# Inverse root-mean-square in the row norms and head norms: ScalarE Ln and Exp replaced by ScalarE Sqrt and VectorE reciprocal

A Trainium2 kernel in raw Bass, reviewed for correctness before it was run.

## The reference

~~~python
import jax
import jax.numpy as jnp
from jax import lax
import numpy as np
D_MODEL = 1024
BATCH = 1
SEQ = 1024
DEPTH = 2
D_FF = 4 * D_MODEL
N_EVEN = (DEPTH + 1) // 2
N_ODD = DEPTH // 2
NORM_EPS = 1e-6
NEG_INF = -1e30
RET_HEADS = 4
RET_DK = D_MODEL // 8
RET_DV = D_MODEL // 8
RET_CHUNK = 128
ROPE_BASE = 10000.0
SWA_HEADS = 8
SWA_KV_HEADS = 2
SWA_HD = D_MODEL // 16
WINDOW = 128
GLA_HEADS = 4
GLA_DK = D_MODEL // (2 * GLA_HEADS)
GLA_DV = D_MODEL // GLA_HEADS
GLA_RANK = 16
GLA_TAU = 16.0
GLA_CHUNK = 64
EV_SPLITS = (RET_HEADS * RET_DK, RET_HEADS * RET_DK, RET_HEADS * RET_DV, RET_HEADS * RET_DV,
             SWA_HEADS * SWA_HD, SWA_KV_HEADS * SWA_HD, SWA_KV_HEADS * SWA_HD)
EV_IN = sum(EV_SPLITS)
EV_MIX = RET_HEADS * RET_DV + SWA_HEADS * SWA_HD
OD_SPLITS = (GLA_HEADS * GLA_DK, GLA_HEADS * GLA_DK, GLA_HEADS * GLA_DV, GLA_HEADS * GLA_DV, GLA_RANK)
OD_IN = sum(OD_SPLITS)
OD_MIX = GLA_HEADS * GLA_DV
kernel_name = 'hybrid_retention_swa_gla_block'
def split_cols(z, sizes):
    idx = np.cumsum(sizes)[:-1].tolist()
    return jnp.split(z, idx, axis=-1)
def rms_norm(x, g):
    xf = x.astype(jnp.float32)
    y = xf * lax.rsqrt(jnp.mean(xf * xf, axis=-1, keepdims=True) + NORM_EPS)
    return (y * g.astype(jnp.float32)).astype(x.dtype)
def head_rms_norm(o, g):
    H, d = o.shape[-2], o.shape[-1]
    y = o * lax.rsqrt(jnp.mean(o * o, axis=-1, keepdims=True) + NORM_EPS)
    return y * g.astype(jnp.float32).reshape(H, d)
def rotary(x, pos):
    half = x.shape[-1] // 2
    inv = ROPE_BASE ** (-jnp.arange(half, dtype=jnp.float32) / half)
    ang = pos.astype(jnp.float32)[:, None] * inv[None, :]
    cos = jnp.cos(ang)[None, :, None, :]
    sin = jnp.sin(ang)[None, :, None, :]
    xf = x.astype(jnp.float32)
    x1, x2 = xf[..., :half], xf[..., half:]
    return jnp.concatenate([x1 * cos - x2 * sin, x1 * sin + x2 * cos], axis=-1).astype(x.dtype)
def retention(q, k, v):
    B, T, H, dk = q.shape
    dv = v.shape[-1]
    C = RET_CHUNK
    N = T // C
    log_gamma = jnp.log1p(-(2.0 ** (-5.0 - jnp.arange(H, dtype=jnp.float32))))
    qf = q.astype(jnp.float32).reshape(B, N, C, H, dk)
    kf = k.astype(jnp.float32).reshape(B, N, C, H, dk) * (dk ** -0.5)
    vf = v.astype(jnp.float32).reshape(B, N, C, H, dv)
    idx = jnp.arange(C, dtype=jnp.float32)
    rel = idx[:, None] - idx[None, :]
    causal = rel >= 0
    decay = jnp.where(causal[None], jnp.exp(log_gamma[:, None, None] * jnp.where(causal, rel, 0.0)[None]), 0.0)
    scores = jnp.einsum('bnihd,bnjhd->bnhij', qf, kf) * decay[None, None]
    o_intra = jnp.einsum('bnhij,bnjhe->bnihe', scores, vf)
    k_dec = jnp.exp(log_gamma[None, :] * (C - 1 - idx)[:, None])
    kv = jnp.einsum('bnjhd,jh,bnjhe->nbhde', kf, k_dec, vf)
    chunk_decay = jnp.exp(log_gamma * C)[None, :, None, None]
    def step(s, kv_n):
        return chunk_decay * s + kv_n, s
    _, s_prev = lax.scan(step, jnp.zeros((B, H, dk, dv), jnp.float32), kv)
    q_dec = jnp.exp(log_gamma[None, :] * (idx + 1.0)[:, None])
    o_cross = jnp.einsum('bnihd,ih,nbhde->bnihe', qf, q_dec, s_prev)
    return (o_intra + o_cross).reshape(B, T, H, dv)
def swa_with_sinks(q, k, v, sinks):
    B, T, Hq, d = q.shape
    Hkv = k.shape[2]
    G = Hq // Hkv
    C = WINDOW
    N = T // C
    qb = q.astype(jnp.float32).reshape(B, N, C, Hkv, G, d) * (d ** -0.5)
    kb = k.astype(jnp.float32).reshape(B, N, C, Hkv, d)
    vb = v.astype(jnp.float32).reshape(B, N, C, Hkv, d)
    kk = jnp.concatenate([jnp.concatenate([jnp.zeros_like(kb[:, :1]), kb[:, :-1]], axis=1), kb], axis=2)
    vv = jnp.concatenate([jnp.concatenate([jnp.zeros_like(vb[:, :1]), vb[:, :-1]], axis=1), vb], axis=2)
    s = jnp.einsum('bnqhgd,bnkhd->bnhgqk', qb, kk)
    qpos = jnp.arange(C)[:, None] + C
    kpos = jnp.arange(2 * C)[None, :]
    diff = qpos - kpos
    allowed = (diff >= 0) & (diff < WINDOW)
    mask = allowed[None] & ((jnp.arange(N)[:, None, None] > 0) | (kpos[None] >= C))
    s = jnp.where(mask[None, :, None, None], s, NEG_INF)
    sink = sinks.astype(jnp.float32).reshape(Hkv, G)[None, None, :, :, None, None]
    m = jnp.maximum(jnp.max(s, axis=-1, keepdims=True), sink)
    p = jnp.exp(s - m)
    denom = jnp.sum(p, axis=-1, keepdims=True) + jnp.exp(sink - m)
    o = jnp.einsum('bnhgqk,bnkhd->bnqhgd', p / denom, vv)
    return o.reshape(B, T, Hq * d)
def gla(q, k, v, log_g):
    B, T, H, dk = q.shape
    dv = v.shape[-1]
    C = GLA_CHUNK
    N = T // C
    qf = q.astype(jnp.float32).reshape(B, N, C, H, dk) * (dk ** -0.5)
    kf = k.astype(jnp.float32).reshape(B, N, C, H, dk)
    vf = v.astype(jnp.float32).reshape(B, N, C, H, dv)
    b = jnp.cumsum(log_g.astype(jnp.float32).reshape(B, N, C, H, dk), axis=2)
    b_last = b[:, :, -1:]
    q_in = qf * jnp.exp(b)
    k_in = kf * jnp.exp(-b)
    causal = jnp.tril(jnp.ones((C, C), dtype=bool))
    a = jnp.where(causal, jnp.einsum('bnihd,bnjhd->bnhij', q_in, k_in), 0.0)
    o_intra = jnp.einsum('bnhij,bnjhe->bnihe', a, vf)
    kv = jnp.einsum('bnjhd,bnjhe->nbhde', kf * jnp.exp(b_last - b), vf)
    chunk_decay = jnp.moveaxis(jnp.exp(b_last[:, :, 0]), 1, 0)
    def step(s, inp):
        kv_n, dec_n = inp
        return dec_n[..., None] * s + kv_n, s
    _, s_prev = lax.scan(step, jnp.zeros((B, H, dk, dv), jnp.float32), (kv, chunk_decay))
    o_cross = jnp.einsum('bnihd,nbhde->bnihe', q_in, s_prev)
    return (o_intra + o_cross).reshape(B, T, H, dv)
def retention_swa_mixer(u, w_in, ret_norm_g, sinks, w_out, pos):
    B, T, _ = u.shape
    z = u @ w_in
    rq, rk, rv, rg, aq, ak, av = split_cols(z, EV_SPLITS)
    rq = rotary(rq.reshape(B, T, RET_HEADS, RET_DK), pos)
    rk = rotary(rk.reshape(B, T, RET_HEADS, RET_DK), pos)
    o_ret = retention(rq, rk, rv.reshape(B, T, RET_HEADS, RET_DV))
    o_ret = head_rms_norm(o_ret, ret_norm_g).reshape(B, T, RET_HEADS * RET_DV).astype(u.dtype) * jax.nn.silu(rg)
    o_att = swa_with_sinks(aq.reshape(B, T, SWA_HEADS, SWA_HD),
                           ak.reshape(B, T, SWA_KV_HEADS, SWA_HD),
                           av.reshape(B, T, SWA_KV_HEADS, SWA_HD), sinks).astype(u.dtype)
    return jnp.concatenate([o_ret, o_att], axis=-1) @ w_out
def gla_mixer(u, w_in, w_gate_up, gate_bias, norm_g, w_out):
    B, T, _ = u.shape
    z = u @ w_in
    q, k, v, r, a_low = split_cols(z, OD_SPLITS)
    log_g = jax.nn.log_sigmoid((a_low @ w_gate_up + gate_bias).astype(jnp.float32)) / GLA_TAU
    o = gla(q.reshape(B, T, GLA_HEADS, GLA_DK), k.reshape(B, T, GLA_HEADS, GLA_DK),
            v.reshape(B, T, GLA_HEADS, GLA_DV), log_g.reshape(B, T, GLA_HEADS, GLA_DK))
    o = head_rms_norm(o, norm_g).reshape(B, T, OD_MIX).astype(u.dtype) * jax.nn.silu(r)
    return o @ w_out
def sq_relu_mlp(u, w_up, w_down):
    return jnp.square(jax.nn.relu(u @ w_up)) @ w_down
def setup_inputs(seed: int = 0) -> dict:
    key = jax.random.key(seed)
    ks = jax.random.split(key, 14)
    f32 = jnp.float32
    def nrm(k, shape, fan_in):
        return jax.random.normal(k, shape, f32) * (fan_in ** -0.5)
    return {
        'x': jax.random.normal(ks[0], (BATCH, SEQ, D_MODEL), f32),
        'norm_g': 1.0 + 0.02 * jax.random.normal(ks[1], (DEPTH, 4, D_MODEL), f32),
        'w_up': nrm(ks[2], (DEPTH, D_MODEL, D_FF), D_MODEL),
        'w_down': nrm(ks[3], (DEPTH, D_FF, D_MODEL), D_FF),
        'ev_w_in': nrm(ks[4], (N_EVEN, D_MODEL, EV_IN), D_MODEL),
        'ev_ret_norm_g': 1.0 + 0.02 * jax.random.normal(ks[5], (N_EVEN, RET_HEADS * RET_DV), f32),
        'ev_sinks': 0.5 * jax.random.normal(ks[6], (N_EVEN, SWA_HEADS), f32),
        'ev_w_out': nrm(ks[7], (N_EVEN, EV_MIX, D_MODEL), EV_MIX),
        'od_w_in': nrm(ks[8], (N_ODD, D_MODEL, OD_IN), D_MODEL),
        'od_w_gate_up': nrm(ks[9], (N_ODD, GLA_RANK, GLA_HEADS * GLA_DK), GLA_RANK),
        'od_gate_bias': 0.1 * jax.random.normal(ks[10], (N_ODD, GLA_HEADS * GLA_DK), f32),
        'od_norm_g': 1.0 + 0.02 * jax.random.normal(ks[11], (N_ODD, OD_MIX), f32),
        'od_w_out': nrm(ks[12], (N_ODD, OD_MIX, D_MODEL), OD_MIX),
    }
def reference(x, norm_g, w_up, w_down, ev_w_in, ev_ret_norm_g, ev_sinks, ev_w_out,
              od_w_in, od_w_gate_up, od_gate_bias, od_norm_g, od_w_out):
    h = x
    pos = jnp.arange(x.shape[1], dtype=jnp.int32)
    for layer in range(DEPTH):
        i = layer // 2
        u = rms_norm(h, norm_g[layer, 0])
        if layer % 2 == 0:
            u = retention_swa_mixer(u, ev_w_in[i], ev_ret_norm_g[i], ev_sinks[i], ev_w_out[i], pos)
        else:
            u = gla_mixer(u, od_w_in[i], od_w_gate_up[i], od_gate_bias[i], od_norm_g[i], od_w_out[i])
        h = h + rms_norm(u, norm_g[layer, 1])
        u = sq_relu_mlp(rms_norm(h, norm_g[layer, 2]), w_up[layer], w_down[layer])
        h = h + rms_norm(u, norm_g[layer, 3])
    return h
_drawn_inputs = setup_inputs
def setup_inputs(seed=0):
    import zlib
    import numpy as np
    out = dict(_drawn_inputs(seed))
    spreads = {}
    factors = {'ev_ret_norm_g': 2.829, 'ev_sinks': 5.484, 'od_norm_g': 5.542}
    for name, (base, spread) in spreads.items():
        noise = np.random.default_rng([zlib.crc32(name.encode()), seed]).standard_normal(out[name].shape)
        drawn = base * np.exp(spread * noise) if base else spread * noise
        out[name] = jnp.asarray(drawn.astype(out[name].dtype))
    for name, factor in factors.items():
        out[name] = (out[name] * factor).astype(out[name].dtype)
    return out
~~~

## The kernel before

This version passed the check below.

Parts that the change does not touch are left out, as marked.

~~~python
from contextlib import ExitStack
import numpy as np
import concourse.bass as bass
from concourse import mybir
F32 = mybir.dt.float32
F32R = mybir.dt.float32r
ALU = mybir.AluOpType
ACT = mybir.ActivationFunctionType
AX = mybir.AxisListType
P = 128
D = 1024
SEQ = 1024
FF = 4 * D
NT = SEQ // P
KT = D // P
HALF = 512
EPS = 1e-6
KB = 1024
RH = 4
AH, AKV, AD = 8, 2, 64
AG = AH // AKV
GH, GDV, GC = 4, 256, 64
TAU = 16.0
FB = 2
NBLK = FF // (FB * P)
RING = 4
NORMS = 5
RET_DECAY = [float(np.exp(np.log1p(-(2.0 ** (-5.0 - h))) * P)) for h in range(RH)]
# ... lines 29 to 48 left out
def build(nc, io):
# ... lines 50 to 61 left out
    C = S + 28 * KB
    ident = at("ident", [P, P], C)
    g_pre = at("g_pre", [P, 4, KT], C + 512)
    ss_post = at("ss_post", [P, 32], C + 640)
    rs_post = at("rs_post", [P, 32], C + 768)
    ss_pre = at("ss_pre", [P, 32], C + 896)
    rs_pre = at("rs_pre", [P, 32], C + 1024)
    eps_col = at("eps_col", [P, 1], C + 1152)
    one_col = at("one_col", [P, 1], C + 1184)
    gate_bias = at("gate_bias", [P, GH], C + 1216)
# ... lines 72 to 90 left out
    X = A0 + 32 * KB
# ... lines 92 to 101 left out
    Z = X + 27 * KB
# ... lines 103 to 109 left out
    rden = at("rden", [P, 2 * NT, AG], Z + 1152)
    ss_head = at("ss_head", [P, NT, 4], Z + 1408)
    rs_head = at("rs_head", [P, NT, 4], Z + 1536)
    qin = at("qin", [P, GH, SEQ], A1)
    kin = at("kin", [P, GH, SEQ], A1 + 16 * KB)
# ... lines 115 to 129 left out
    ps = nc.alloc_psum_tensor("ps", [P, 8, HALF], F32)
    h_mid = [nc.dram_tensor(f"h_mid{n}", [SEQ, D], F32).ap() for n in range(3)]
    r_mid = nc.dram_tensor("r_mid", [SEQ, D], F32).ap()
# ... lines 133 to 136 left out
    def cols(w, c0):
        return w.rearrange("(k p) n -> p k n", p=P)[:, :, c0:c0 + P]
    def pair(w, j, c0):
        return w[2 * j * P:(2 * j + 2) * P, c0:c0 + HALF].rearrange("(k p) n -> p k n", p=P)
    def rows(w, f):
        return w[f * P:(f + 1) * P, :]
    ev, od = io["ev_w_in"][0], io["od_w_in"][0]
    RV, RG, AQ, AK, AV = 1024, 1536, 2048, 2560, 2688
    ev_cols = [P * n for n in range(8)] + [AQ + P * n for n in range(4)] + [AK, AV]
    ev_src = [cols(ev, c) for c in ev_cols] + [pair(ev, j, c) for c in (RV, RG) for j in range(4)]
    OD_IN = io["od_w_in"].shape[2]
    od_cols = [OD_IN - P] + [c + P * h for h in range(GH) for c in (0, 512)]
    od_src = [cols(od, c) for c in od_cols] + [pair(od, j, 1024 + HALF * c) for c in range(4) for j in range(4)]
    EV0 = 0
    OP0 = EV0 + len(ev_src)
    ML0 = OP0 + KT
    OD0 = ML0 + 2 * FF // P
    OP1 = OD0 + len(od_src)
    ML1 = OP1 + KT
    CHUNKS = ML1 + 2 * FF // P
    IPB = [EV0, OD0]
    OPB = [OP0, OP1]
    MLB = [ML0, ML1]
    ctx = ExitStack()
    def sem(name):
        return ctx.enter_context(nc.semaphore(name))
    with ctx:
        raw_in = [sem(f"raw_in{s}") for s in range(RING)]
        hi_done, lo_done, w_used = sem("hi_done"), sem("lo_done"), sem("w_used")
        const_in, tab_in, eps_set = sem("const_in"), sem("tab_in"), sem("eps_set")
        h_in = [sem(f"h_in{s}") for s in range(2)]
        h_out = [sem(f"h_out{s}") for s in range(2)]
        gpost_in = sem("gpost_in")
        ss_post_done, ln_post_done, rs_post_done = sem("ss_post_done"), sem("ln_post_done"), sem("rs_post_done")
        ss_pre_done, ln_pre_done, rs_pre_done = sem("ss_pre_done"), sem("ln_pre_done"), sem("rs_pre_done")
        yn_done, hn_done, xn_done = sem("yn_done"), sem("hn_done"), sem("xn_done")
        un_turned, uhi_done, ulo_done = sem("un_turned"), sem("uhi_done"), sem("ulo_done")
        proj_out, proj_taken, silu_done = sem("proj_out"), sem("proj_taken"), sem("silu_done")
        rope_in, rope_a_done, rope_b_done = sem("rope_in"), sem("rope_a_done"), sem("rope_b_done")
        y_zero, y_out, y_added = sem("y_zero"), sem("y_out"), sem("y_added")
        up_out, relu_done, sq_done, hhi_done, hlo_done = (sem(n) for n in (
            "up_out", "relu_done", "sq_done", "hhi_done", "hlo_done"))
        ssh_done, lnh_done, rsh_done = sem("ssh_done"), sem("lnh_done"), sem("rsh_done")
        mix_done, mix_turned, mhi_done, mlo_done = (sem(n) for n in ("mix_done", "mix_turned", "mhi_done", "mlo_done"))
        r_scored, r_kturned, r_masked, r_kdec, r_qdec, r_kv, r_state, r_o, r_ocopied = (sem(n) for n in (
            "r_scored", "r_kturned", "r_masked", "r_kdec", "r_qdec", "r_kv", "r_state", "r_o", "r_ocopied"))
        nsink_done, a_scored, a_masked, a_max, a_shift, a_esum, a_exp, a_esink, a_turned, a_pt, a_pv, a_den, a_rden, a_done = (
            sem(n) for n in ("nsink_done", "a_scored", "a_masked", "a_max", "a_shift", "a_esum", "a_exp", "a_esink",
                             "a_turned", "a_pt", "a_pv", "a_den", "a_rden", "a_done"))
        keep_set, gate_in, alow_done, gate_out, g_abs, g_e, g_ln, g_min, g_lg, g_b, g_eb, g_emb, g_dif, g_ekd, g_decs = (
            sem(n) for n in ("keep_set", "gate_in", "alow_done", "gate_out", "g_abs", "g_e", "g_ln", "g_min", "g_lg",
                             "g_b", "g_eb", "g_emb", "g_dif", "g_ekd", "g_decs"))
        kd_done, kd_turned, kd_taken = sem("kd_done"), sem("kd_turned"), sem("kd_taken")
        odg_in, rmul_done, r_stored = sem("odg_in"), sem("rmul_done"), [sem(f"r_stored{s}") for s in range(2)]
        gs_zero, c_out, c_masked, c_kv, c_s1, c_s2, c_o, c_ocopied = (sem(n) for n in (
            "gs_zero", "c_out", "c_masked", "c_kv", "c_s1", "c_s2", "c_o", "c_ocopied"))
        r_in = [sem(f"r_in{s}") for s in range(2)]
        block = ctx.enter_context(nc.Block())
        def banks(n_single, n_group, ring):
            seq = [e % ring for e in range(n_single)] + list(range(8)) * n_group
            before = [max([f for f in range(e) if seq[f] == b], default=-1) for e, b in enumerate(seq)]
            return seq, before
        EV_SINGLE, OD_SINGLE = 28, 18
        ev_bank, ev_before = banks(EV_SINGLE, 2, 8)
        od_bank, od_before = banks(OD_SINGLE, 4, 6)
        EV_OUTS, OD_OUTS = len(ev_bank), len(od_bank)
        Y_OP = [0, 64 + 16 * NBLK]
        Y_ML = [64, 128 + 16 * NBLK]
        Y_END = [None, Y_OP[0] + 64, Y_ML[0] + 16 * NBLK, Y_OP[1] + 64, Y_ML[1] + 16 * NBLK]
        EV_TAKEN = EV_OUTS - 8
        SILU = [8, 8 + 16]
        def released(n):
            for l in range(2):
                r, outs, single = n - IPB[l], [0, EV_OUTS][l], [14, 9][l]
                if 0 <= r < len([ev_src, od_src][l]):
                    if r < single:
# ... lines 213 to 340 left out
            for n in range(2):
                op_load(1, n)
            for q in range(NT):
                store_r(q)
            for n in range(2, RING):
                op_load(1, n)
            for q in range(NT, 2 * NT):
                store_r(q)
            sp.wait_ge(proj_out, EV_OUTS + OD_OUTS)
            sp.dma_start(gmask[:, :], io["t_gmask"]).then_inc(tab_in, 16)
            for s in range(2):
                sp.wait_ge(r_stored[s], 16 * NT)
            for t in range(NT):
                if t >= 2:
                    sp.wait_ge(mix_done, NT + t - 1)
                sp.dma_start(rload[:, t % 2, :], r_mid[t * P:(t + 1) * P, :]).then_inc(r_in[t % 2], 16)
            for n in range(RING, KT):
                op_load(1, n)
            pass_norm(3, lambda: [ml_load(1, n) for n in range(RING)])
            ml_loop(1)
            for n in range(RING + 4 * FB * ML_ROUNDS, 2 * FF // P):
                ml_load(1, n)
            pass_norm(4, lambda: None)
            for s in range(2):
                sp.wait_ge(h_out[s], 16 * 16)
        @block.scalar
        def _(act):
            def split_hi(n):
                s = n % RING
                act.wait_ge(raw_in[s], (n // RING + 1) * 16)
                if n >= RING:
                    act.wait_ge(*released(n - RING))
                nc.scalar.activation(w_hi[:, s, :], w_raw[:, s, :], ACT.Copy).then_inc(hi_done, 1)
            def rsqrt_mean(ss, rs, width, ready, count, ln_sem, rs_sem):
                act.wait_ge(ready, count)
                nc.scalar.activation(rs, ss, ACT.Ln, scale=1.0 / width, bias=eps_col[:, 0:1]).then_inc(ln_sem, 1)
                act.wait_ge(ln_sem, count)
                nc.scalar.activation(rs, rs, ACT.Exp, scale=-0.5).then_inc(rs_sem, 1)
            junk = ps[:, 0:2, :].rearrange("p a n -> p (a n)")
            def norm(j):
                for t in range(NT):
                    m = NT * j + t
                    if j >= 1:
                        c, n = m - 8, m - 7
                        act.wait_ge(y_added, Y_END[j] - 16 + 2 * t + 2)
                        nc.scalar.activation(junk, y[:, t, :], ACT.Square, accum_out=ss_post[:, c:c + 1]).then_inc(ss_post_done, 1)
                        rsqrt_mean(ss_post[:, c:c + 1], rs_post[:, c:c + 1], D, ss_post_done, n, ln_post_done, rs_post_done)
                        if j < NORMS - 1:
                            act.wait_ge(hn_done, n)
                    else:
                        act.wait_ge(h_in[m % 2], 16 * (m // 2 + 1))
                    if j < NORMS - 1:
                        nc.scalar.activation(junk, h_tile[:, m % 2, :], ACT.Square, accum_out=ss_pre[:, m:m + 1]).then_inc(ss_pre_done, 1)
                        rsqrt_mean(ss_pre[:, m:m + 1], rs_pre[:, m:m + 1], D, ss_pre_done, m + 1, ln_pre_done, rs_pre_done)
                if j == NORMS - 1:
                    return
                for half in range(2):
                    for k in range(KT):
                        q = 16 * j + 8 * half + k
                        act.wait_ge(un_turned, q + 1)
                        nc.scalar.activation(u_hi[:, k, half * HALF:(half + 1) * HALF], ps[:, 2 + k % 2, :], ACT.Identity,
                                             scale=g_pre[:, j, k:k + 1]).then_inc(uhi_done, 1)
            def out_product(n0):
                split_hi(n0 + 4)
                split_hi(n0 + 5)
            def head_norms(width, c):
                if c == 0:
                    act.wait_ge(ssh_done, NT)
                else:
                    act.wait_ge(ssh_done, 2 * NT)
                flat = "p t h -> p (t h)"
                nc.scalar.activation(rs_head[:, :, :].rearrange(flat), ss_head[:, :, :].rearrange(flat), ACT.Ln, scale=1.0 / width,
                                     bias=eps_col[:, 0:1]).then_inc(lnh_done, 1)
                act.wait_ge(lnh_done, c + 1)
                nc.scalar.activation(rs_head[:, :, :].rearrange(flat), rs_head[:, :, :].rearrange(flat), ACT.Exp, scale=-0.5).then_inc(rsh_done, 1)
            def turn_mix(l):
                for t in range(NT):
                    act.wait_ge(mix_turned, NT * l + t + 1)
                    b = 2 * (t % 2)
                    nc.scalar.activation(mixT_hi[:, :, t * P:(t + 1) * P],
                                         ps[:, b:b + 2, :].rearrange("p a (k n) -> p (a k) n", n=P), ACT.Copy).then_inc(mhi_done, 1)
            def even_projection():
                for n in range(len(ev_src)):
                    if n == len(ev_src) - 1:
                        for t in range(NT):
                            e = EV_TAKEN + t
                            act.wait_ge(proj_out, e + 1)
                            nc.scalar.activation(rgate[:, t, :], ps[:, ev_bank[e], :], ACT.Silu).then_inc(silu_done, 1)
                    split_hi(EV0 + n + RING)
            def even_mixer():
                act.wait_ge(tab_in, 8 * 16)
                for c in range(NT):
                    act.wait_ge(r_o, c + 1)
                    nc.scalar.activation(mix[:, c, 0:HALF], ps[:, 2, :], ACT.Copy).then_inc(r_ocopied, 1)
                    act.wait_ge(r_ocopied, c + 1)
                    for h in range(RH):
                        part = ps[:, 2, h * P:(h + 1) * P]
                        ins = nc.scalar.activation(part, part, ACT.Square, accum_out=ss_head[:, c, h:h + 1])
                    ins.then_inc(ssh_done, 1)
                    for g in range(AKV):
                        a = AKV * c + g
                        k0 = P if c == 0 else 0
                        act.wait_ge(a_shift, a + 1)
                        if a:
                            act.wait_ge(a_turned, a)
                        for j in range(AG):
                            ins = nc.scalar.activation(aexp[:, j, k0:2 * P], asc[:, j, k0:2 * P], ACT.Exp, bias=nshift[:, a, j:j + 1],
                                                       accum_out=rsum[:, a, j:j + 1])
                        ins.then_inc(a_exp, 1)
                        act.wait_ge(a_esum, a + 1)
                        nc.scalar.activation(esink[:, a, :], esink[:, a, :], ACT.Exp).then_inc(a_esink, 1)
                        act.wait_ge(a_turned, a + 1)
                        if a:
# ... lines 454 to 481 left out
            def split_hi_in_loop(n, i):
                s = n % RING
                act.wait_ge(raw_in[s], i * (16 * 4 * FB // RING) + 16 * (n // RING + 1))
                used, count = released(n - RING)
                act.wait_ge(used, i * (32 if used is y_out else 8) + count)
                nc.scalar.activation(w_hi[:, s, :], w_raw[:, s, :], ACT.Copy).then_inc(hi_done, 1)
            def mlp(l):
# ... lines 489 to 522 left out
            def gate(h):
                row = ps[:, 6:8, :].rearrange("p a n -> p (a n)")
                act.wait_ge(gate_out, h + 1)
                if h >= 1:
                    act.wait_ge(proj_taken, EV_TAKEN + 2 + 4 * h)
                nc.scalar.activation(gt1[:, :], row, ACT.Abs, bias=gate_bias[:, h:h + 1]).then_inc(g_abs, 1)
                act.wait_ge(g_abs, h + 1)
                nc.scalar.activation(gt1[:, :], gt1[:, :], ACT.Exp, scale=-1.0).then_inc(g_e, 1)
                act.wait_ge(g_e, h + 1)
                nc.scalar.activation(gt1[:, :], gt1[:, :], ACT.Ln, bias=one_col[:, 0:1]).then_inc(g_ln, 1)
                act.wait_ge(g_b, h + 1)
                nc.scalar.activation(geb[:, :], gb[:, :], ACT.Exp, scale=1.0 / TAU).then_inc(g_eb, 1)
                nc.scalar.activation(gt1[:, :], gb[:, :], ACT.Exp, scale=-1.0 / TAU).then_inc(g_emb, 1)
                act.wait_ge(g_dif, h + 1)
                nc.scalar.activation(gt2[:, :], gt2[:, :], ACT.Exp, scale=1.0 / TAU).then_inc(g_ekd, 1)
            def odd_projection():
                for n in range(len(od_src)):
# ... lines 540 to 551 left out
            def odd_mixer():
                for p in range(NT):
# ... lines 554 to 556 left out
                    for h in range(GH):
                        part = ps[:, 2 + h // 2, (h % 2) * GDV:(h % 2 + 1) * GDV]
                        ins = nc.scalar.activation(part, part, ACT.Square, accum_out=ss_head[:, p, h:h + 1])
                    ins.then_inc(ssh_done, 1)
                head_norms(GDV, 1)
                turn_mix(1)
            odd_projection()
            odd_mixer()
            for n in range(0, KT - 2, 2):
                out_product(OPB[1] + n)
            norm(3)
            out_product(OPB[1] + KT - 2)
            mlp(1)
            norm(4)
        @block.vector
        def _(dve):
            def split_lo(n, s=None, i=None):
                s = n % RING
                dve.wait_ge(hi_done, n + 1 if i is None else i * (4 * FB) + (n + 1))
                nc.vector.tensor_tensor(w_lo[:, s, :], w_raw[:, s, :], w_hi[:, s, :].bitcast(F32), ALU.subtract).then_inc(lo_done, 1)
            def take_add(idx, t, dh, off=None):
                dve.wait_ge(y_out, idx + 1 if off is None else off + (idx + 1))
                part = y[:, t, dh * HALF:(dh + 1) * HALF]
                nc.vector.tensor_tensor(part, ps[:, 4 + (2 * t + dh) % 4, :], part, ALU.add).then_inc(y_added, 1)
            def norm(j, adds=None):
                if j >= 1:
                    dve.wait_ge(gpost_in, 16 * j)
                for step in range(NT + 2):
                    t = step
                    if j >= 1 and t < NT:
                        for dh in range(2):
                            take_add(Y_END[j] - 16 + 2 * t + dh, t, dh)
                    t = step - 1
                    if j >= 1 and 0 <= t < NT:
                        m, n = 8 * j + t, 8 * j + t - 7
                        dve.wait_ge(rs_post_done, n)
                        nc.vector.scalar_tensor_tensor(out=y[:, t, :], in0=y[:, t, :], scalar=rs_post[:, n - 1:n], in1=g_post[:, :],
                                                       op0=ALU.mult, op1=ALU.mult).then_inc(yn_done, 1)
                        dve.wait_ge(yn_done, n)
                        dve.wait_ge(h_in[m % 2], 16 * (m // 2 + 1))
                        nc.vector.tensor_tensor(h_tile[:, m % 2, :], h_tile[:, m % 2, :], y[:, t, :], ALU.add).then_inc(hn_done, 1)
                    t = step - 2
                    if j < NORMS - 1 and 0 <= t < NT:
                        m = 8 * j + t
                        dve.wait_ge(rs_pre_done, m + 1)
                        nc.vector.tensor_scalar(y[:, t, :], h_tile[:, m % 2, :], rs_pre[:, m:m + 1], None, ALU.mult).then_inc(xn_done, 1)
                if j == NORMS - 1:
                    return
                for half in range(2):
                    for k in range(KT):
                        q = 16 * j + 8 * half + k
                        cs = slice(half * HALF, (half + 1) * HALF)
                        dve.wait_ge(uhi_done, q + 1)
                        nc.vector.scalar_tensor_tensor(out=u_lo[:, k, cs], in0=ps[:, 2 + k % 2, :], scalar=g_pre[:, j, k:k + 1],
                                                       in1=u_hi[:, k, cs].bitcast(F32), op0=ALU.mult, op1=ALU.subtract).then_inc(ulo_done, 1)
            def out_blocks(l):
                dve.wait_ge(y_zero, 2 * l + 1)
                for b in range(KT // 2 - 1):
                    for t in range(NT):
                        for dh in range(2):
                            take_add(Y_OP[l] + 16 * b + 2 * t + dh, t, dh)
                    for f in range(2):
                        split_lo(OPB[l] + 2 * b + f + RING)
            def even_projection():
                dve.wait_ge(rope_in, 2 * 16)
                e = 0
                for n in range(len(ev_src)):
                    if n < 8:
                        dst = qT if n < 4 else kT
                        for half in range(2):
                            cs = slice(half * HALF, (half + 1) * HALF)
                            z = ps[:, ev_bank[e], :]
                            dve.wait_ge(proj_out, e + 1)
                            if e:
                                dve.wait_ge(proj_taken, e)
                            nc.vector.tensor_tensor(rope_a[:, :], z, rope[:, 0, cs], ALU.mult).then_inc(rope_a_done, 1)
                            nc.vector.tensor_tensor(rope_b[64:P, :], z[0:64, :], rope[0:64, 1, cs], ALU.mult).then_inc(rope_b_done, 1)
                            nc.vector.tensor_tensor(rope_b[0:64, :], z[64:P, :], rope[64:P, 1, cs], ALU.mult).then_inc(rope_b_done, 1)
# ... lines 635 to 667 left out
            def even_mixer():
# ... lines 669 to 671 left out
                for c in range(NT):
                    flat = "p (h n) -> p h n"
                    dve.wait_ge(r_scored, c + 1)
                    if c:
                        dve.wait_ge(r_o, c)
                    nc.vector.tensor_tensor(scoreT[:, :, :], ps[:, 0, :].rearrange(flat, n=P), decT[:, :, :], ALU.mult).then_inc(r_masked, 1)
                    dve.wait_ge(r_kturned, c + 1)
                    if c:
                        dve.wait_ge(r_kv, c)
                    nc.vector.tensor_tensor(kdec[:, :, :], ps[:, 1, :].rearrange(flat, n=P), k_dec[:, :].unsqueeze(2).broadcast_to([P, RH, P]),
                                            ALU.mult).then_inc(r_kdec, 1)
                    dve.wait_ge(r_kv, c + 1)
# ... lines 684 to 688 left out
                            ins = nc.vector.tensor_copy(rstate[:, 1, h, :], kv)
                        else:
                            ins = nc.vector.scalar_tensor_tensor(out=rstate[:, (c + 1) % 2, h, :], in0=rstate[:, c % 2, h, :],
                                                                 scalar=RET_DECAY[h], in1=kv, op0=ALU.mult, op1=ALU.add)
                    ins.then_inc(r_state, 1)
                    for g in range(AKV):
                        a = AKV * c + g
                        k0 = P if c == 0 else 0
                        nk = 2 * P - k0
                        dve.wait_ge(a_scored, a + 1)
                        if a:
                            dve.wait_ge(a_exp, a)
                        sc = ps[:, 4:6, :].rearrange("p b (j n) -> p (b j) n", n=2 * P)[:, :, k0:2 * P]
                        mask = amask[:, k0:2 * P].unsqueeze(1).broadcast_to([P, AG, nk])
                        nc.vector.scalar_tensor_tensor(out=asc[:, :, k0:2 * P], in0=sc, scalar=AD ** -0.5, in1=mask,
                                                       op0=ALU.mult, op1=ALU.add).then_inc(a_masked, 1)
                        dve.wait_ge(a_masked, a + 1)
                        nc.vector.tensor_reduce(nmax[:, a, :], asc[:, :, k0:2 * P], AX.X, ALU.max, negate=True).then_inc(a_max, 1)
                        dve.wait_ge(a_max, a + 1)
                        hs = slice(AG * g, AG * (g + 1))
                        nc.vector.tensor_tensor(nshift[:, a, :], nmax[:, a, :], nsinks[:, hs], ALU.min).then_inc(a_shift, 1)
                        dve.wait_ge(a_shift, a + 1)
                        nc.vector.tensor_tensor(esink[:, a, :], nshift[:, a, :], sinks[:, hs], ALU.add).then_inc(a_esum, 1)
                        dve.wait_ge(a_esink, a + 1)
                        nc.vector.tensor_tensor(rden[:, a, :], rsum[:, a, :], esink[:, a, :], ALU.add).then_inc(a_den, 1)
                        dve.wait_ge(a_den, a + 1)
                        nc.vector.reciprocal(rden[:, a, :], rden[:, a, :]).then_inc(a_rden, 1)
                        dve.wait_ge(a_rden, a + 1)
                        dve.wait_ge(a_pv, a + 1)
                        nc.vector.tensor_tensor(mix[:, c, HALF + 256 * g:HALF + 256 * (g + 1)].rearrange("p (j b n) -> p b j n", b=2, n=AD),
                                                ps[:, 4, 0:256].rearrange("p (b j n) -> p b j n", b=2, n=AD),
                                                rden[:, a, :].rearrange("p (b j) -> p b j", b=2).unsqueeze(3).broadcast_to([P, 2, 2, AD]),
                                                ALU.mult).then_inc(a_done, 1)
                dve.wait_ge(rsh_done, 1)
                dve.wait_ge(r_ocopied, NT)
                for t in range(NT):
                    for h in range(RH):
                        hc = slice(h * P, (h + 1) * P)
                        ins = nc.vector.scalar_tensor_tensor(out=mix[:, t, hc], in0=mix[:, t, hc], scalar=rs_head[:, t, h:h + 1],
                                                             in1=rgate[:, t, hc], op0=ALU.mult, op1=ALU.mult)
                    ins.then_inc(mix_done, 1)
                turn_mix(0)
            def turn_mix(l):
                for t in range(NT):
                    b = 2 * (t % 2)
                    cs = slice(t * P, (t + 1) * P)
                    dve.wait_ge(mhi_done, NT * l + t + 1)
                    nc.vector.tensor_tensor(mixT_lo[:, :, cs], ps[:, b:b + 2, :].rearrange("p a (k n) -> p (a k) n", n=P),
                                            mixT_hi[:, :, cs].bitcast(F32), ALU.subtract).then_inc(mlo_done, 1)
            def mlp_up(l, b, i=None):
                off = 0 if i is None else i * 8
                for f in range(FB):
                    for half in range(2):
                        q = 4 * NBLK * l + 4 * b + 2 * f + half
                        cs = slice(half * HALF, (half + 1) * HALF)
                        dve.wait_ge(relu_done, off + (q + 1))
                        nc.vector.tensor_tensor(sq[:, q % 2, :], relu[:, q % 2, :], relu[:, q % 2, :], ALU.mult).then_inc(sq_done, 1)
                        dve.wait_ge(sq_done, off + (q + 1))
                        dve.wait_ge(hhi_done, off + (q + 1))
                        nc.vector.tensor_tensor(hid_lo[:, b % 2, f, cs], sq[:, q % 2, :], hid_hi[:, b % 2, f, cs].bitcast(F32),
                                                ALU.subtract).then_inc(hlo_done, 1)
                    n = MLB[l] + (f if b == 0 else FB + 4 * (b - 1) + f) + RING
                    if n < CHUNKS:
                        split_lo(n, i=i)
            def mlp_down(l, b, i=None):
                off = 0 if i is None else i * 32
                for t in range(NT):
# ... lines 756 to 826 left out
                            nc.vector.tensor_copy(gv[:, t, c * HALF:(c + 1) * HALF], ps[:, od_bank[e], :]).then_inc(proj_taken, 1)
                            e += 1
                    elif n in (20, 24):
                        dve.wait_ge(odg_in, 16)
                        for t in range(NT):
                            c = n // 4 - 5
                            q = NT * c + t
                            dve.wait_ge(silu_done, SILU[0] + q + 1)
                            nc.vector.tensor_tensor(rstage[:, q % 2, :], rstage[:, q % 2, :], od_g[:, c * HALF:(c + 1) * HALF],
                                                    ALU.mult).then_inc(rmul_done, 1)
                            e += 1
                    split_lo(OD0 + n + RING)
            def odd_mixer():
                dve.wait_ge(tab_in, 9 * 16)
                dve.wait_ge(gs_zero, 1)
                for p in range(NT):
                    dve.wait_ge(c_out, p + 1)
                    if p:
                        dve.wait_ge(c_o, p)
                    nc.vector.tensor_tensor(aTm[:, :, :], ps[:, 0, :].rearrange("p (h n) -> p h n", n=P),
                                            gmask[:, :].unsqueeze(1).broadcast_to([P, GH, P]), ALU.mult).then_inc(c_masked, 1)
                    for part, done in ((0, c_s1), (1, c_s2)):
                        dve.wait_ge(c_kv, 2 * p + part + 1)
                        if part:
                            dve.wait_ge(c_s1, p + 1)
                        elif p:
                            dve.wait_ge(c_s2, p)
                        for h in range(GH):
                            kv = ps[:, 4 + 2 * part + h // 2, (h % 2) * GDV:(h % 2 + 1) * GDV]
                            ins = nc.vector.scalar_tensor_tensor(out=gstate[:, (2 * p + part + 1) % 4, h, :], in0=gstate[:, (2 * p + part) % 4, h, :],
                                                                 scalar=g_dec[:, h, 2 * p + part:2 * p + part + 1], in1=kv,
                                                                 op0=ALU.mult, op1=ALU.add)
                        ins.then_inc(done, 1)
                dve.wait_ge(rsh_done, 2)
                for t in range(NT):
                    dve.wait_ge(r_in[t % 2], 16 * (t // 2 + 1))
                    for h in range(GH):
                        hc = slice(h * GDV, (h + 1) * GDV)
                        ins = nc.vector.scalar_tensor_tensor(out=mix[:, t, hc], in0=mix[:, t, hc], scalar=rs_head[:, t, h:h + 1],
                                                             in1=rload[:, t % 2, hc], op0=ALU.mult, op1=ALU.mult)
                    ins.then_inc(mix_done, 1)
                turn_mix(1)
            nc.vector.memset(eps_col[:, :], EPS)
            nc.vector.memset(one_col[:, :], 1.0).then_inc(eps_set, 1)
            dve.wait_ge(const_in, 6 * 16)
            norm(0)
            for n in range(RING):
                split_lo(n)
            even_projection()
            even_mixer()
            out_blocks(0)
            norm(1)
            for f in range(2):
                split_lo(OPB[0] + KT - 2 + f + RING)
            mlp(0)
            norm(2)
            for f in range(2):
                split_lo(OD0 - FB + f + RING)
            odd_projection()
            odd_mixer()
            out_blocks(1)
            norm(3)
            for f in range(2):
                split_lo(OPB[1] + KT - 2 + f + RING)
            mlp(1)
            norm(4)
        @block.gpsimd
        def _(pool):
            def clear_y(n, ready, count):
                pool.wait_ge(ready, count)
                nc.gpsimd.memset(y[:, :, :], 0.0).then_inc(y_zero, 1)
            pool.wait_ge(tab_in, 8 * 16)
# ... lines 899 to 918 left out
        def _(pe):
# ... lines 920 to 988 left out
            def retention(c):
# ... lines 990 to 1002 left out
                if c:
                    pe.wait_ge(r_state, c)
                    pe.wait_ge(ssh_done, c)
                for h in range(RH):
                    o = ps[:, 2, h * P:(h + 1) * P]
# ... lines 1008 to 1015 left out
            def window(c, g):
# ... lines 1017 to 1020 left out
                for j in range(AG):
                    hq = AG * g + HEAD_ORDER[j]
                    rs = slice(64 * (hq % 2), 64 * (hq % 2) + 64)
                    mm = nc.tensor.matmul(ps[:, 4 + j // 2, (j % 2) * 256 + k0:(j % 2 + 1) * 256], aqT[rs, hq // 2, c * P:(c + 1) * P],
                                          akT[rs, g, (c - 1) * P + k0:(c + 1) * P], start=True, stop=True)
                mm.then_inc(a_scored, 1)
                pe.wait_ge(a_exp, a + 1)
# ... lines 1028 to 1135 left out
            def gla(p):
# ... lines 1137 to 1142 left out
                for part, done in ((0, c_s1), (1, c_s2)):
                    if p:
                        pe.wait_ge(done, p)
                    for h in range(GH):
                        rs = slice(64 * part, 64 * part + 64)
                        mm = nc.tensor.matmul(ps[:, 4 + 2 * part + h // 2, (h % 2) * GDV:(h % 2 + 1) * GDV], kd[rs, p, h, :],
                                              gv[rs, p, h * GDV:(h + 1) * GDV], start=True, stop=True)
                    mm.then_inc(c_kv, 1)
                pe.wait_ge(c_masked, p + 1)
                if p:
                    pe.wait_ge(c_s2, p)
                    pe.wait_ge(ssh_done, NT + p)
                for h in range(GH):
                    o = ps[:, 2 + h // 2, (h % 2) * GDV:(h % 2 + 1) * GDV]
                    nc.tensor.matmul(o, aTm[:, h, :], gv[:, p, h * GDV:(h + 1) * GDV], start=True, stop=False)
                    for part in range(2):
                        if part and h == 0:
                            pe.wait_ge(c_s1, p + 1)
                        rs = slice(64 * part, 64 * part + 64)
                        mm = nc.tensor.matmul(o[rs, :], qin[:, h, p * P + 64 * part:p * P + 64 * part + 64], gstate[:, (2 * p + part) % 4, h, :],
                                              start=False, stop=True)
                mm.then_inc(c_o, 1)
# ... lines 1165 to 1189 left out
HEAD_ORDER = (0, 2, 1, 3)
ML_ROUNDS = (NBLK - 2) // 2
_INS = ["x", "norm_g", "w_up", "w_down", "ev_w_in", "ev_ret_norm_g", "ev_sinks", "ev_w_out",
        "od_w_in", "od_w_gate_up", "od_gate_bias", "od_norm_g", "od_w_out"]
def kernel(**inputs):
# ... lines 1195 to 1199 left out
    io = {n: nc.dram_tensor(n, a.shape, mybir.dt.from_np(a.dtype), kind="ExternalInput").ap() for n, a in arrays.items()}
    io["out"] = nc.dram_tensor("out", (1, SEQ, D), F32, kind="ExternalOutput").ap()
# ... lines 1202 to 1205 left out
~~~

## The change

Every normalisation needs 1/sqrt(mean + eps). It was formed on ScalarE as Ln followed by Exp with scale -0.5, with a wait between the two. The new version takes the root in one ScalarE `Sqrt` with the mean scale and eps bias folded in, and VectorE inverts it in place just before using it. The intermediate semaphores become `rt_post_done`, `rt_pre_done` and `rth_done`, while `rs_post_done`, `rs_pre_done` and `rsh_done` are now raised by the VectorE reciprocal.

~~~diff
--- before.py
+++ after.py
@@ -166,18 +166,18 @@
         const_in, tab_in, eps_set = sem("const_in"), sem("tab_in"), sem("eps_set")
         h_in = [sem(f"h_in{s}") for s in range(2)]
         h_out = [sem(f"h_out{s}") for s in range(2)]
         gpost_in = sem("gpost_in")
-        ss_post_done, ln_post_done, rs_post_done = sem("ss_post_done"), sem("ln_post_done"), sem("rs_post_done")
-        ss_pre_done, ln_pre_done, rs_pre_done = sem("ss_pre_done"), sem("ln_pre_done"), sem("rs_pre_done")
+        ss_post_done, rt_post_done, rs_post_done = sem("ss_post_done"), sem("rt_post_done"), sem("rs_post_done")
+        ss_pre_done, rt_pre_done, rs_pre_done = sem("ss_pre_done"), sem("rt_pre_done"), sem("rs_pre_done")
         yn_done, hn_done, xn_done = sem("yn_done"), sem("hn_done"), sem("xn_done")
         un_turned, uhi_done, ulo_done = sem("un_turned"), sem("uhi_done"), sem("ulo_done")
         proj_out, proj_taken, silu_done = sem("proj_out"), sem("proj_taken"), sem("silu_done")
         rope_in, rope_a_done, rope_b_done = sem("rope_in"), sem("rope_a_done"), sem("rope_b_done")
         y_zero, y_out, y_added = sem("y_zero"), sem("y_out"), sem("y_added")
         up_out, relu_done, sq_done, hhi_done, hlo_done = (sem(n) for n in (
             "up_out", "relu_done", "sq_done", "hhi_done", "hlo_done"))
-        ssh_done, lnh_done, rsh_done = sem("ssh_done"), sem("lnh_done"), sem("rsh_done")
+        ssh_done, rth_done, rsh_done = sem("ssh_done"), sem("rth_done"), sem("rsh_done")
         mix_done, mix_turned, mhi_done, mlo_done = (sem(n) for n in ("mix_done", "mix_turned", "mhi_done", "mlo_done"))
         r_scored, r_kturned, r_masked, r_kdec, r_qdec, r_kv, r_state, r_o, r_ocopied = (sem(n) for n in (
             "r_scored", "r_kturned", "r_masked", "r_kdec", "r_qdec", "r_kv", "r_state", "r_o", "r_ocopied"))
         nsink_done, a_scored, a_masked, a_max, a_shift, a_esum, a_exp, a_esink, a_turned, a_pt, a_pv, a_den, a_rden, a_done = (
@@ -370,29 +370,27 @@
                 act.wait_ge(raw_in[s], (n // RING + 1) * 16)
                 if n >= RING:
                     act.wait_ge(*released(n - RING))
                 nc.scalar.activation(w_hi[:, s, :], w_raw[:, s, :], ACT.Copy).then_inc(hi_done, 1)
-            def rsqrt_mean(ss, rs, width, ready, count, ln_sem, rs_sem):
+            def root_mean(ss, rs, width, ready, count, rt_sem):
                 act.wait_ge(ready, count)
-                nc.scalar.activation(rs, ss, ACT.Ln, scale=1.0 / width, bias=eps_col[:, 0:1]).then_inc(ln_sem, 1)
-                act.wait_ge(ln_sem, count)
-                nc.scalar.activation(rs, rs, ACT.Exp, scale=-0.5).then_inc(rs_sem, 1)
+                nc.scalar.activation(rs, ss, ACT.Sqrt, scale=1.0 / width, bias=eps_col[:, 0:1]).then_inc(rt_sem, 1)
             junk = ps[:, 0:2, :].rearrange("p a n -> p (a n)")
             def norm(j):
                 for t in range(NT):
                     m = NT * j + t
                     if j >= 1:
                         c, n = m - 8, m - 7
                         act.wait_ge(y_added, Y_END[j] - 16 + 2 * t + 2)
                         nc.scalar.activation(junk, y[:, t, :], ACT.Square, accum_out=ss_post[:, c:c + 1]).then_inc(ss_post_done, 1)
-                        rsqrt_mean(ss_post[:, c:c + 1], rs_post[:, c:c + 1], D, ss_post_done, n, ln_post_done, rs_post_done)
+                        root_mean(ss_post[:, c:c + 1], rs_post[:, c:c + 1], D, ss_post_done, n, rt_post_done)
                         if j < NORMS - 1:
                             act.wait_ge(hn_done, n)
                     else:
                         act.wait_ge(h_in[m % 2], 16 * (m // 2 + 1))
                     if j < NORMS - 1:
                         nc.scalar.activation(junk, h_tile[:, m % 2, :], ACT.Square, accum_out=ss_pre[:, m:m + 1]).then_inc(ss_pre_done, 1)
-                        rsqrt_mean(ss_pre[:, m:m + 1], rs_pre[:, m:m + 1], D, ss_pre_done, m + 1, ln_pre_done, rs_pre_done)
+                        root_mean(ss_pre[:, m:m + 1], rs_pre[:, m:m + 1], D, ss_pre_done, m + 1, rt_pre_done)
                 if j == NORMS - 1:
                     return
                 for half in range(2):
                     for k in range(KT):
@@ -408,12 +406,10 @@
                     act.wait_ge(ssh_done, NT)
                 else:
                     act.wait_ge(ssh_done, 2 * NT)
                 flat = "p t h -> p (t h)"
-                nc.scalar.activation(rs_head[:, :, :].rearrange(flat), ss_head[:, :, :].rearrange(flat), ACT.Ln, scale=1.0 / width,
-                                     bias=eps_col[:, 0:1]).then_inc(lnh_done, 1)
-                act.wait_ge(lnh_done, c + 1)
-                nc.scalar.activation(rs_head[:, :, :].rearrange(flat), rs_head[:, :, :].rearrange(flat), ACT.Exp, scale=-0.5).then_inc(rsh_done, 1)
+                nc.scalar.activation(rs_head[:, :, :].rearrange(flat), ss_head[:, :, :].rearrange(flat), ACT.Sqrt, scale=1.0 / width,
+                                     bias=eps_col[:, 0:1]).then_inc(rth_done, 1)
             def turn_mix(l):
                 for t in range(NT):
                     act.wait_ge(mix_turned, NT * l + t + 1)
                     b = 2 * (t % 2)
@@ -588,8 +584,10 @@
                             take_add(Y_END[j] - 16 + 2 * t + dh, t, dh)
                     t = step - 1
                     if j >= 1 and 0 <= t < NT:
                         m, n = 8 * j + t, 8 * j + t - 7
+                        dve.wait_ge(rt_post_done, n)
+                        nc.vector.reciprocal(rs_post[:, n - 1:n], rs_post[:, n - 1:n]).then_inc(rs_post_done, 1)
                         dve.wait_ge(rs_post_done, n)
                         nc.vector.scalar_tensor_tensor(out=y[:, t, :], in0=y[:, t, :], scalar=rs_post[:, n - 1:n], in1=g_post[:, :],
                                                        op0=ALU.mult, op1=ALU.mult).then_inc(yn_done, 1)
                         dve.wait_ge(yn_done, n)
@@ -597,8 +595,10 @@
                         nc.vector.tensor_tensor(h_tile[:, m % 2, :], h_tile[:, m % 2, :], y[:, t, :], ALU.add).then_inc(hn_done, 1)
                     t = step - 2
                     if j < NORMS - 1 and 0 <= t < NT:
                         m = 8 * j + t
+                        dve.wait_ge(rt_pre_done, m + 1)
+                        nc.vector.reciprocal(rs_pre[:, m:m + 1], rs_pre[:, m:m + 1]).then_inc(rs_pre_done, 1)
                         dve.wait_ge(rs_pre_done, m + 1)
                         nc.vector.tensor_scalar(y[:, t, :], h_tile[:, m % 2, :], rs_pre[:, m:m + 1], None, ALU.mult).then_inc(xn_done, 1)
                 if j == NORMS - 1:
                     return
@@ -718,8 +718,11 @@
                         nc.vector.tensor_tensor(mix[:, c, HALF + 256 * g:HALF + 256 * (g + 1)].rearrange("p (j b n) -> p b j n", b=2, n=AD),
                                                 ps[:, 4, 0:256].rearrange("p (b j n) -> p b j n", b=2, n=AD),
                                                 rden[:, a, :].rearrange("p (b j) -> p b j", b=2).unsqueeze(3).broadcast_to([P, 2, 2, AD]),
                                                 ALU.mult).then_inc(a_done, 1)
+                dve.wait_ge(rth_done, 1)
+                heads = rs_head[:, :, :].rearrange("p t h -> p (t h)")
+                nc.vector.reciprocal(heads, heads).then_inc(rsh_done, 1)
                 dve.wait_ge(rsh_done, 1)
                 dve.wait_ge(r_ocopied, NT)
                 for t in range(NT):
                     for h in range(RH):
@@ -856,8 +859,11 @@
                             ins = nc.vector.scalar_tensor_tensor(out=gstate[:, (2 * p + part + 1) % 4, h, :], in0=gstate[:, (2 * p + part) % 4, h, :],
                                                                  scalar=g_dec[:, h, 2 * p + part:2 * p + part + 1], in1=kv,
                                                                  op0=ALU.mult, op1=ALU.add)
                         ins.then_inc(done, 1)
+                dve.wait_ge(rth_done, 2)
+                heads = rs_head[:, :, :].rearrange("p t h -> p (t h)")
+                nc.vector.reciprocal(heads, heads).then_inc(rsh_done, 1)
                 dve.wait_ge(rsh_done, 2)
                 for t in range(NT):
                     dve.wait_ge(r_in[t % 2], 16 * (t // 2 + 1))
                     for h in range(GH):
~~~

## The check

The check is the build for the chip, then a run in the instruction-level simulator with its race detector on. The run must end, and the outputs must be finite and agree with the reference within bounds. The ways it can end:

A. it passes
B. a data race: two accesses to the same memory (SBUF, PSUM or DRAM) that nothing orders, a PSUM bank conflict among them
C. a semaphore race: a wait that different increments can meet, or an increment or clear that is not ordered with a wait and can change what the wait sees
D. deadlock or hang: instructions wait on each other for ever, whether the build finds the cycle, the simulator stops, or the run times out
E. NaN or inf turns up in an output or on the way
F. wrong values: finite, but they differ from the reference by more than the check allows
G. a read of memory that was never written or still holds another tile's data, or an access out of bounds
H. the build refuses the kernel: no space, an operand or instruction that the hardware rules do not allow, or a check of the builder such as low-precision accumulation
I. the chip stops the program with an error

## The review, before the run

**Row norms, RAW.** ScalarE writes a column of `rs_post` with Sqrt and raises `rt_post_done`. VectorE executes `dve.wait_ge(rt_post_done, n)`, inverts the column in place, raises `rs_post_done`, and waits for `n` before using it as a pointer scalar. That last wait is needed because the Trainium skill's VectorE page says the drain does not make a same-engine read-after-write safe. The pre-norm path has the same shape. Sqrt reads `ss` only after `act.wait_ge(ready, count)`, so the Square's accumulator has landed.

**Counts, NT = 8.**
- `rt_post_done` and `rs_post_done` are raised once per row for j = 1..4, 32 times each. The wait value `8*j + t - 7` runs from 1 to 32.
- `rt_pre_done` and `rs_pre_done` are raised for j = 0..3, also 32 times. The wait `m + 1` runs from 1 to 32.
- `rth_done` and `rsh_done` are raised twice, against waits of 1 and 2.
- Each semaphore has one incrementing engine. The norms lie outside the MLP hardware loop, so no loop offset is missing.

**Deadlock.** For row t, ScalarE does the post Square and Sqrt, waits for `hn_done`, then does the pre Square and Sqrt. VectorE in step t+1 has already added row t+1. It then waits for `rt_post_done` of row t and raises `hn_done`. Only after that does it wait for `rt_pre_done` of row t-1. Each wait sits where the old `rs_*_done` wait sat and depends on an earlier ScalarE instruction. ScalarE in the shown code never waits on a reciprocal, so no cycle appears.

**Removed ScalarE self-wait.** Dropping `act.wait_ge(ln_sem, count)` could unorder two things.
- The `junk` banks 0 and 1 are written by successive Squares. Each Square is followed by the `ready` wait before the Sqrt, so the previous Square is complete.
- `ss_head` is read by the first head Sqrt and rewritten by the odd mixer's Squares. The order runs from `rth_done` to VectorE, through `mix_done` and PE's `mix_turned`, to ScalarE's wait in `turn_mix(0)`.

**In-place writes now on a second engine.** `rs_post` and `rs_pre` have one column per row, never reused. `rs_head` is reused by the odd layer. The even reciprocal precedes the even VectorE reads, which already had to precede the odd ScalarE write, so the old ordering covers it. Anything else laid over the Z region is ordered after those reads in the same way.

**Buffers behind the old signals.** `y` is scaled only after `rt_post_done`, which implies ScalarE's Square of that row has finished. Overwriting `y` by `xn` and recycling `h_tile` both follow `rt_pre_done`, which implies the `h_tile` Square has finished. PE's later use of banks 0 and 1 still follows from `xn_done`.

**Shapes and operands.** The head reciprocal covers `[128, 32]` through the same flattening that ScalarE used. All operands are fp32 in SBUF starting at partition 0, with one tensor input. VectorE `reciprocal` is already used on `rden`. The semaphore total is unchanged, because three names are replaced by three.

**Numerics.** sqrt(ss/width + 1e-6) is at least 1e-3, so the inverse is finite and at most 1000. The Trainium skill's ScalarE page measures Sqrt at up to 58 ULP and Exp at up to 165, and recommends VectorE's reciprocal over ScalarE's Rsqrt. Accuracy should not get worse. Sqrt needs another table set. The build places the table loads.

**Least trusted place.** The head norms, because `rs_head` is shared by two layers, lies in a reused region, and the call `head_norms(..., 0)` is in lines not shown. A hidden use of a removed name would stop the build. The renaming is consistent in every line shown.

Chances: A 93%, B 2%, C 1%, D 1%, E 0.5%, F 1%, G 0.5%, H 1%, I 0%.

Forecast: A

## The result

The version passed the check.

## Why

The run passed, so the build accepted the kernel, the simulator ended, the race detector found nothing and the outputs were within bounds. The reasons below come from reading the code. No variant with a part left out was run.

**Same-engine read after write.** VectorE writes one column of `rs_post` with `reciprocal` and reads it in the next instruction as the pointer scalar. `dve.wait_ge(rs_post_done, n)` stands between the two, and `rs_pre_done` and `rsh_done` do the same on the other two paths. Deleting those waits as redundant would leave the read unordered (not run).

**Hand-over from ScalarE.** `dve.wait_ge(rt_post_done, n)` precedes the in-place inversion. Per row the kernel raises `rt_post_done` once and `rs_post_done` once. For j = 1 to 4 and t = 0 to 7, `n = 8 * j + t - 7` runs from 1 to 32, matching 32 increments. For j = 0 to 3, `m + 1` also runs from 1 to 32. The head semaphores are each raised twice, against waits of 1 and 2. Had ScalarE kept raising `rs_post_done` as well, two engines would have met one wait, and the count would no longer show that the inverse had landed (not run).

**No cycle.** For row t, ScalarE issues the post Sqrt, then `act.wait_ge(hn_done, n)`, then the pre Square and Sqrt. VectorE adds row t+1, waits for the post Sqrt of row t, inverts it and raises `hn_done`. In that same step it then waits for the pre Sqrt of row t-1. ScalarE issued that Sqrt before starting row t, so each of these waits points to earlier work. Moving the pre work of row t ahead of the post work of row t in VectorE's step would have made each engine wait for the other (not run).

**Earlier readers of shared buffers.** The old signal on ScalarE's side also showed that its Square of `y` or `h_tile` had ended. The new one still does: Sqrt follows `act.wait_ge(ready, count)`, which the Square raises, so `rt_post_done` and `rt_pre_done` imply it. The scaling of `y` and the later overwriting of `y` therefore stay ordered after ScalarE's reads.

**Reuse of storage.** `rs_post` and `rs_pre` have 32 columns and use each once. `rs_head` serves both layers. The even reciprocal and its readers precede `mix_done`, and ScalarE reaches the odd Sqrt only after its `mix_turned` waits for layer 0. The link from `mix_done` to `mix_turned`, and ScalarE's call of `turn_mix(0)`, are in lines left out above. The change puts the new write before readers that already needed this ordering.

**Numerics.** The root is taken of mean plus 1e-6, so it is at least about 1e-3 and its inverse at most about 1000. An `eps_col` bias left out would have made an all-zero row divide by zero (not run).

The evidence does not settle the error margin, any change in run time, or the position of the even layer's `head_norms` call, which is in lines left out.

## On a chip

The result shown is a simulator pass, and no chip run is shown. The Trainium skill's page "ScalarE: Activation LUTs" measures Sqrt at up to 58 ULP over [1,2) against a loose generation budget of 65536 ULP, and charges about 2.7 µs for each switch to a different table set. Accuracy over this kernel's own range of means, and the cost of any added switches, are therefore open.

## The review in hindsight

The forecast was right. The deciding step was treating each replaced signal as two, one for the root and one for the inverse. The review counted both over every trip, and noted that the root's signal still implies the end of ScalarE's Square, so the old protection of `y`, `h_tile` and the junk banks survives.

One sentence is too loose: "ScalarE in the shown code never waits on a reciprocal". ScalarE names no `rs_*_done` semaphore, but it waits for `hn_done`, which VectorE raises only after the post reciprocal of the same row, and for `mix_turned`, which the review's own chain places behind `mix_done`, raised after the head reciprocal of that layer. These indirect waits close no cycle with the roots, because the Sqrt that each such reciprocal waits for is one that ScalarE has already issued. The conclusion holds, but the stated ground for it should have been this ordering.

The review rightly marked the shared `rs_head` as the least trusted place. Its chain through PE's `mix_turned` rests partly on lines left out.

## What to carry to other kernels

When part of a computation moves to another engine, split the old completion signal into a hand-over and a final one, and check that each has a single raiser and the right count. List everything the old signal also promised, such as the end of an earlier read, and show which new signal still promises it. Keep a semaphore wait between a VectorE write of a per-partition scalar and its use by the next VectorE instruction, since program order does not make that read safe. For deadlock, follow indirect waits too, not only those that name the changed semaphore.
